# A change to a kernel

A Trainium2 kernel in raw Bass. Each change is traced through the code before it is run; then its result is given, and at the end why.

## The inputs

From the reference program:

~~~python
D_MODEL = 1024
BATCH = 1
SEQ = 256
DEPTH = 2
HEAD_DIM = 64
N_SB_HEADS = 12
SB_WIDTH = N_SB_HEADS * HEAD_DIM
N_MEM_HEADS = 4
MEM_WIDTH = N_MEM_HEADS * HEAD_DIM
MEM_TOKENS = 256
MIX_WIDTH = SB_WIDTH + MEM_WIDTH
POOL_WINDOWS = (2, 4, 8, 16)
N_POOL_GROUPS = len(POOL_WINDOWS)
POOL_WIDTH = SB_WIDTH
POOL_GROUP = POOL_WIDTH // N_POOL_GROUPS
D_FF = -(-8 * D_MODEL // (3 * 256)) * 256
SB_BLOCK = 128
N_A_LAYERS = DEPTH // 2
N_B_LAYERS = DEPTH - N_A_LAYERS
EPS = 1e-6
DEPTH_2 = 1
PLE_DIM = 256
RMS_EPS = 1e-6
A_HEAD_DIM = 64
A_HEADS = D_MODEL // 128
A_WIDTH = A_HEADS * A_HEAD_DIM
MOBA_BLOCK = 256
MOBA_TOPK = 3
Q_CHUNK = 16
REL_BUCKETS = 32
REL_MAX_EXACT = REL_BUCKETS // 2
REL_MAX_DIST = 128
B_HEAD_DIM = 64
B_HEADS = D_MODEL // 128
B_WIDTH = B_HEADS * B_HEAD_DIM
DECAY_RANK = 64
ICLR_RANK = 64
GN_EPS = 64e-5
A_COLS = 4 * A_WIDTH
RW_COLS = 4 * B_WIDTH + DECAY_RANK + ICLR_RANK
IN_COLS = A_COLS + RW_COLS + 2 * D_MODEL
_drawn_inputs = setup_inputs
def setup_inputs(seed=0):
    out = dict(first_inputs(seed))
    for name, value in second_inputs(seed + 1).items():
        if name != "x":
            out[name + "_2"] = value
    return out
def setup_inputs(seed=0):
    import zlib
    import numpy as np
    out = dict(_drawn_inputs(seed))
    spreads = {}
    factors = {'mem_norm': 8.0,
     'b_norm_mix': 6.059,
     'k_k_2': 13.474,
     'ln_x_b_2': 4.283,
     'kv_norm': 3.185,
     'b_norm_ffn': 4.811}
    for name, (base, spread) in spreads.items():
        noise = np.random.default_rng([zlib.crc32(name.encode()), seed]).standard_normal(out[name].shape)
        drawn = base * np.exp(spread * noise) if base else spread * noise
        out[name] = __import__('jax').numpy.asarray(drawn.astype(out[name].dtype))
    for name, factor in factors.items():
        out[name] = (out[name] * factor).astype(out[name].dtype)
    return out
~~~

## The kernel

This version passes the check below. Parts that the changes do not touch are left out, as marked.

~~~python
from contextlib import ExitStack
import numpy as np
import concourse.bass as bass
from concourse import mybir
from concourse.alu_op_type import AluOpType as ALU
ACT = mybir.ActivationFunctionType
F32 = mybir.dt.float32
F32R = mybir.dt.float32r
AX_X = mybir.AxisListType.X
P = 128
D = 1024
T = 256
KD = D // P
# ... lines 14 to 16 left out
FF = 2816
KF = FF // P
# ... lines 19 to 29 left out
U_GUA = 12
N_GU = KF
U_DNA = U_GUA + N_GU
# ... lines 33 to 55 left out
UNIT = 16 * P
DN_TILES = KF // 2
SLOTS = 4
# ... lines 59 to 61 left out
    for u0 in (U_DNA, U_DNB):
# ... lines 63 to 98 left out
def program(nc, io, out):
    ctx = ExitStack()
    with ctx:
        def sem(name):
            return ctx.enter_context(nc.semaphore(name))
        def sb(name, shape, dt=F32, scope=None):
            return (scope or ctx).enter_context(nc.sbuf_tensor(name, shape, dt))
        hi = sb("hi", [P, SLOTS, UNIT], F32R)
        arrival = ExitStack()
        raw = sb("raw", [P, SLOTS, UNIT], F32, arrival)
# ... lines 109 to 114 stand in the diff
        gfp = sb("gfp", [P, KD])
        fnsq = sb("fnsq", [P, KD])
        RS = sb("RS", [P, 2, T])
        RSC = sb("RSC", [P, 2, 2])
        RV = sb("RV", [P, T + 2])
        ACC = sb("ACC", [P, 2, T])
        SQT = sb("SQT", [P, 2, T])
        ident = sb("ident", [P, P])
        ones = sb("ones", [P, P])
        rows_ = ExitStack()
        PR = sb("PR", [P, 2, 2, T], F32, rows_)
        PTS = sb("PTS", [P, 2, 2, T], F32, rows_)
        rows_.close()
        YBH = sb("YBH", [P, 4, T], F32R)
        YBL = sb("YBL", [P, 4, T], F32R)
        MX = sb("MX", [P, 2, 2])
        NM = sb("NM", [P, 2, 2])
# ... lines 132 to 137 stand in the diff
        MV = sb("MV", [P, 2, 2, T], F32, block1)
        QM = sb("QM", [P, 2, T], F32, block1)
        nones = sb("nones", [P, P], F32, block1)
        ntri = sb("ntri", [P, P], F32, block1)
        before = sb("before", [P, 2 * P], F32, block1)
        notbefore = sb("notbefore", [P, 3 * P], F32, block1)
        GU = sb("GU", [P, 2, 2, T], F32, block1)
        SG = sb("SG", [P, 2, T], F32, block1)
        layer_a = ExitStack()
        MEM = sb("MEM", [P, KD, T], F32, layer_a)
        PADW = T + 16
        squares_ = ExitStack()
        SQ8 = sb("SQ8", [P, KD, T], F32, squares_)
        squares_.close()
# ... lines 152 to 156 left out
        layer_a.close()
        OH = GU[0:32, 0, 0, :]
        RB = SG[0:32, 0, 0:8]
        STAGE = GU[0:8, 1, :, :].rearrange("p a b -> p (a b)")
# ... lines 161 to 200 left out
        gram_a = ExitStack()
# ... lines 202 to 205 left out
        gram_a.close()
# ... lines 207 to 210 left out
        MB = sb("MB", [P, 2, 4, CHUNK], F32, mats)
        TOK = sb("TOK", [P, 3, 4, P], F32, mats)
        solve = ExitStack()
        RHS = sb("RHS", [P, 2, 4, P], F32, solve)
        solve.close()
        ST8 = sb("ST8", [P, 4, 2, HALF], F32, mats)
        GT = sb("GT", [P, 2, 2, HALF], F32, mats)
        MC = ACC[:, :, :].rearrange("p h (q c) -> p h q c", q=4)
        YQ = SQT
        mats.close()
# ... lines 221 to 236 stand in the diff
        eh_ready, el_ready = sem("eh_ready"), sem("el_ready")
        gate_in, silu_done, h_done = sem("gate_in"), sem("silu_done"), sem("h_done")
        sq_done, stat_done, rv_done, rs_done = sem("sq_done"), sem("stat_done"), sem("rv_done"), sem("rs_done")
        const_done = sem("const_done")
        plain_done = sem("plain_done")
        pool_chain, dve_chain, act_chain = sem("pool_chain"), sem("dve_chain"), sem("act_chain")
        att_logits, att_max, att_exp, att_norm = sem("att_logits"), sem("att_max"), sem("att_exp"), sem("att_norm")
        att_turned, att_copied, att_pv, att_out = sem("att_turned"), sem("att_copied"), sem("att_pv"), sem("att_out")
        pads_done, inv_done, pooled_done = sem("pads_done"), sem("inv_done"), sem("pooled_done")
        first_in, second_in, one_in = sem("first_in"), sem("second_in"), sem("one_in")
# ... lines 247 to 280 left out
        def over_units(eng, u0, n, body):
            if n >= 8:
                with eng.Fori(0, n // 4) as i:
                    for j in range(4):
                        body(i * 4 + (u0 + j), (u0 + j) % 4)
                done = n - n % 4
            else:
                done = 0
            for j in range(done, n):
                body(u0 + j, (u0 + j) % 4)
# ... lines 291 to 329 left out
        def twice(a):
            return a.unsqueeze(1).to_broadcast([P, 2, T])
# ... lines 332 to 355 left out
        first, then = recurrence(0), recurrence(1)
# ... lines 357 to 359 left out
        for p, at in enumerate((9, 13, 18, 22)):
# ... lines 361 to 408 left out
        GRAM_BANKS = ((NA, NB), (LOG1, TR), (LOG1, TR))
# ... lines 410 to 416 left out
        def _(sp):
# ... lines 418 to 423 left out
            def load(u, s, n):
                if not isinstance(u, int) or u >= SLOTS:
                    sp.wait_ge(unit_done, u - SLOTS + 1)
# ... lines 427 to 439 left out
            sp.dma_start(X[:, :, :], io["x"]).then_inc(x_in, 16)
# ... lines 441 to 443 left out
            for u0, n, off in ((4, U_DNA - 4, 0), (U_DNA, N_DN, U_DNA), (U_K, U_DNB - U_K, N_DN),
# ... lines 445 to 448 left out
                w = DN_TILES * P if n == N_DN else UNIT
# ... lines 450 to 454 left out
            for t0, t1 in ((0, 2), (2, 4), (4, 6), (6, 7), (7, 8)):
                sp.wait_ge(out_ready, t1)
                sp.dma_start(out[:, t0:t1, :], X[:, t0:t1, :]).then_inc(stored, 16)
            sp.wait_ge(stored, 80)
        @block.tensor
        def _(pe):
            def half_ready(u, half):
                pe.wait_ge(hi_ready, u * 2 + 1 + half)
                pe.wait_ge(lo_ready, u * 2 + 1 + half)
            def bank_free(g):
                if not isinstance(g, int) or g >= 2:
                    pe.wait_ge(evac_done, g - 1)
            def product(dst, wh, wl, xh, xl, first, last):
# ... lines 468 to 473 stand in the diff
                in_pieces = isinstance(u, int) and u == U_MEMA
                for m in range(2):
                    if in_pieces:
                        pe.wait_ge(piece_hi, m + 1)
                        pe.wait_ge(piece_lo, m + 1)
                    else:
                        half_ready(u, m)
                    for k in range(KD):
                        if in_pieces and k == KD // 2:
                            half_ready(u, m)
                        if ready is not None and m == 0:
                            ready(k)
                        c = slice((m * KD + k) * P, (m * KD + k + 1) * P)
                        last = product(PROJ[gp][:, m * T:(m + 1) * T], hi[:, slot, c], lo[:, slot, c],
                                       rh[:, k0 + k, :], rl[:, k0 + k, :], m == 0 and k == 0, k == KD - 1)
                last.then_inc(unit_done, 1)
            def tokens(u, s, g, gp, rh, rl, k0=0, between=None):
                slot = s
                bank_free(g)
                half_ready(u, 1 if between is None else 0)
                for i in range(2):
                    if between is not None and i == 1:
                        between()
                    for k in range(KD):
# ... lines 498 to 500 left out
                        wh, wl = (w[:, slot, k * T:(k + 1) * T] for w in (hi, lo))
# ... lines 502 to 505 left out
                last.then_inc(unit_done, 1)
            def from_x(base):
                def ready(k):
                    pe.wait_ge(xh_ready, base + k + 1)
                    pe.wait_ge(xl_ready, base + k + 1)
                return ready
            def from_e(base):
                def ready(k):
                    pe.wait_ge(eh_ready, base + k + 1)
                    pe.wait_ge(el_ready, base + k + 1)
# ... lines 516 to 524 left out
            def stats(n, cols):
                if n == 6:
                    pe.wait_ge(plain_done, 1)
                    pe.wait_ge(rv_done, 6)
                    nc.tensor.matmul(STAT[:, 0:T], ones[:, :], ACC[:, 0, :], start=True, stop=True,
                                     skip_group_check=True).then_inc(stat_done, 1)
                    return
                need(pe, rv_done, n)
                if n < 2:
                    pe.wait_ge(sums_done, n + 1)
                    last = nc.tensor.matmul(STAT[:, 0:T], ones[:, :], ACC[:, n, :], start=True, stop=True,
                                            skip_group_check=True)
# ... lines 537 to 545 left out
                if n == 7:
                    pe.wait_ge(y_sq, 4)
                    for m in (6, 7):
                        last = nc.tensor.matmul(STAT[:, 0:T], ones[:, :], SGT[:, m, :], start=False, stop=(m == 7),
                                                skip_group_check=True)
# ... lines 551 to 556 left out
            def simple(rh, rl, k0, ready, kind=channels):
                def unit(u):
                    g = first_group(u)
                    if kind is channels:
                        channels(u, u % 4, g, g % 2, rh, rl, k0, ready(u))
                    else:
                        tokens(u, u % 4, g, g % 2, rh, rl, k0)
# ... lines 564 to 580 left out
            def half(u, n):
# ... lines 582 to 585 left out
                if u in V_UNITS:
                    for k in range(KD):
# ... lines 588 to 590 left out
                        wh, wl = (w[:, u % 4, k * T:(k + 1) * T] for w in (hi, lo))
# ... lines 592 to 594 left out
                else:
                    half_ready(u, n)
                    for k in range(KD):
                        c = slice((n * KD + k) * P, (n * KD + k + 1) * P)
                        last = product(dst, hi[:, u % 4, c], lo[:, u % 4, c], HH[:, 8 + k, :], HL[:, 8 + k, :],
                                       n == 0 and k == 0, k == KD - 1)
                if n == 1:
                    last.then_inc(unit_done, 1)
            def out_part(j, m, n0, n1):
                u = U_OUTB + j
                g = first_group(u)
                if n0 == 0 and m == 0:
                    bank_free(g)
                if n0 == 0:
                    half_ready(u, m)
                for n in range(n0, n1):
                    pe.wait_ge(mh_ready, 8 + n + 1)
                    pe.wait_ge(ml_ready, 8 + n + 1)
                    t = tile_of(n)
                    c = slice((m * KD + t) * P, (m * KD + t + 1) * P)
                    last = product(PROJ[g % 2][:, m * T:(m + 1) * T], hi[:, u % 4, c], lo[:, u % 4, c],
                                   HH[:, t, :], HL[:, t, :], m == 0 and n == 0, n == 7)
                if m == 1 and n1 == 8:
                    last.then_inc(unit_done, 1)
# ... lines 619 to 628 stand in the diff
                def half(u, s):
                    h = (s - u0) % 2
                    turn = ((s - u0) % 4) // 2
                    if h == 0:
                        g = (u - u0) // 2 + g0 if isinstance(u, int) else None
                        if g is not None:
                            bank_free(g)
                        else:
                            pe.wait_ge(evac_done, half_i[0] * 2 + (g0 + turn - 1))
                    if h == 1:
                        pe.wait_ge(hl_ready, N_GU * (layer + 1))
                    for k in range(DN_TILES):
                        if k == 0:
                            half_ready(u, 0)
                        if k == 6:
# ... lines 644 to 651 stand in the diff
                with pe.Fori(0, N_DN // 4) as i:
                    half_i[0] = i
                    for j in range(4):
                        half(i * 4 + (u0 + j), (u0 + j) % 4)
            def first_k(u):
                return from_x(16) if u == U_K else None
            def operands(g):
                layer, h = divmod(g, 4)
                q = HALF * (h % 2)
                return (QM[q:q + HALF, h // 2, :], MK[q:q + HALF, layer, h // 2, :],
                        lambda sj: MV[:, layer, sj, h * HALF:(h + 1) * HALF], q)
            def logits(g):
                if g % 2:
                    return
                pe.wait_ge(evac_done, first_group(U_IN) + 1)
# ... lines 667 to 675 left out
            def turn(g):
# ... lines 677 to 695 left out
            def grouped(b):
# ... lines 697 to 711 left out
                bank = (LOG[0], LOG[1], OUTP[0])[b]
# ... lines 713 to 723 left out
            def blogits(g):
                if g == 5:
                    return
                pe.wait_ge(evac_done, first_group(M_UNITS[0]) + 1)
                pe.wait_ge(rv_done, 4)
                pe.wait_ge(att_copied, {4: 4, 6: 5, 7: 7}[g])
                both = (4, 5) if g == 4 else (g,)
# ... lines 731 to 735 left out
                last.then_inc(att_logits, len(both))
# ... lines 737 to 753 left out
            def sbz(h):
                pe.wait_ge(evac_done, first_group(max(Q_UNITS[h // 4], K_UNITS[h // 4])) + 1)
# ... lines 756 to 760 left out
                for own in (True, False):
                    for n in (h, h + 1):
                        q = HALF * (n % 2)
                        Q, K = QT[q:q + HALF, n // 2, :], KT[q:q + HALF, n // 2, :]
                        if own:
                            nc.tensor.matmul(z_bank(n)[:, 0:P], K[:, P:T], Q[:, P:T], start=True, stop=False,
                                             skip_group_check=True)
                        else:
                            last = nc.tensor.matmul(z_bank(n)[:, P:3 * P], K[:, 0:P], Q, start=False, stop=False,
                                                    skip_group_check=True)
                last.then_inc(sb_z, 2)
            def sbcum(h):
# ... lines 773 to 775 left out
                nc.tensor.matmul(z[:, 2 * P:3 * P], nones[:, :], s[:, 0:P], start=False, stop=True,
                                 skip_group_check=True).then_inc(sb_cum, 1)
            def sbpv(pair):
                pe.wait_ge(sb_wt, 2 * pair + 2)
                pe.wait_ge(evac_done, first_group(V_UNITS[pair // 2]) + 1)
                bank = out_bank(f"s{pair}")
                for sj in range(2):
                    for h in (2 * pair, 2 * pair + 1):
                        q = HALF * (h % 2)
                        W, c = WT[:, h % 2, :], slice(h * HALF, (h + 1) * HALF)
                        if sj == 0:
                            nc.tensor.matmul(bank[q:q + HALF, 0:T], V[:, 0, c], W[:, P:3 * P], start=True, stop=False,
                                             skip_group_check=True)
                        else:
                            last = nc.tensor.matmul(bank[q:q + HALF, P:T], V[:, 1, c], W[:, 0:P], start=False, stop=True,
                                                    skip_group_check=True)
# ... lines 792 to 812 left out
            def fill(u, half, part=None):
                g = first_group(u)
                ks = range(KD) if part is None else range(part * KD // 2, (part + 1) * KD // 2)
                first = not part
# ... lines 817 to 826 left out
                elif U_VA <= u < U_ZA:
# ... lines 828 to 831 left out
                    for k in ks:
                        xh, xl = (r[:, k, half * P:(half + 1) * P] for r in (XH, XL))
                        wh, wl = (w[:, u % 4, k * T:(k + 1) * T] for w in (hi, lo))
# ... lines 835 to 846 left out
                if half == 1 and part != 0:
                    last.then_inc(unit_done, 1)
# ... lines 849 to 860 left out
            def unit_lr(u):
# ... lines 862 to 869 left out
                last.then_inc(unit_done, 1)
# ... lines 871 to 915 left out
            def mlog(p):
                pe.wait_ge(evac_done, first_group(U_KA + 1) + 1)
# ... lines 918 to 936 left out
            def mpv(p):
# ... lines 938 to 940 left out
                pe.wait_ge(evac_done, first_group(U_VA + 1) + 1)
# ... lines 942 to 948 left out
            A_, B_, C_ = NA, NB, NC
# ... lines 950 to 962 left out
            def grams(g, wave):
# ... lines 964 to 967 left out
                banks = GRAM_BANKS[wave]
# ... lines 969 to 978 left out
                for n, operands_ in enumerate(pairs):
                    for q in range(4):
                        for par in range(2):
                            for hh in range(2):
# ... lines 983 to 987 left out
                                if n == len(pairs) - 1 and q == 3 and par == 1:
                                    last.then_inc(filled[banks[hh]], 1)
# ... lines 990 to 1087 left out
            def sa(g):
                banks = (C_, LOG1)
# ... lines 1090 to 1092 left out
                for c in range(4):
# ... lines 1094 to 1096 left out
                    for ctl in range(2):
                        for hh in range(2):
# ... lines 1099 to 1101 left out
                            if c == 3 and ctl == 1:
                                last.then_inc(filled[banks[hh]], 1)
            def state(g):
                banks = (B_, A_)
# ... lines 1106 to 1117 left out
            def yt(g):
                banks = (B_, A_)
# ... lines 1120 to 1122 left out
                def local(w, x, done):
                    for q in range(4):
                        for hh in range(2):
                            for par in range(2):
# ... lines 1127 to 1129 left out
                                if done and q == 3 and hh == 1:
                                    last.then_inc(filled[banks[par]], 1)
# ... lines 1132 to 1147 left out
            def pair_of(u0, groups, ready):
                for k0, k1 in groups:
                    for u in (u0, u0 + 1):
# ... lines 1151 to 1161 left out
                        if k1 == KD:
                            last.then_inc(unit_done, 1)
            def out2_first():
                pair_of(U_OUT2, ((0, 6), (6, 8)), from_x(40))
            def eup(j):
# ... lines 1167 to 1170 left out
                rows(U_EUP, first_group(U_EUP) + j, 4 * j, 2, PH, PL).then_inc(part_done if j < 3 else unit_done, 1)
            def unit_pb(u):
# ... lines 1173 to 1181 left out
                last.then_inc(unit_done, 1)
# ... lines 1183 to 1185 left out
            def unit_egate(u):
# ... lines 1187 to 1192 left out
                elif u == U_EGATE + 3:
                    g = first_group(u)
                    bank_free(g)
                    for m in range(2):
# ... lines 1197 to 1201 left out
                        last.then_inc(half_out if m == 0 else unit_done, 1)
# ... lines 1203 to 1221 left out
        def _(act):
            def split_hi(u, s, n):
# ... lines 1224 to 1230 left out
                nc.scalar.activation(hi[:, s, 0:h], raw[:, s, 0:h], ACT.Copy).then_inc(hi_ready, 1)
                if isinstance(u, int) and u == 1:
                    act.wait_ge(loaded[s], 16)
                nc.scalar.activation(hi[:, s, h:n], raw[:, s, h:n], ACT.Copy).then_inc(hi_ready, 1)
# ... lines 1235 to 1255 left out
            def split_tile(dst, src, gain, ready):
                kw = {"scale": gain} if gain is not None else {}
                nc.scalar.activation(dst, src, ACT.Copy, **kw).then_inc(ready, 1)
# ... lines 1259 to 1265 left out
            def mem_in_():
                nc.scalar.preload_act_table_set("sqrt_and_others")
                w = UNIT // 4
                def upper(n, into):
                    c = slice(n * w, (n + 1) * w)
                    nc.scalar.activation(hi[:, 0, c], raw[:, 0, c], ACT.Copy).then_inc(into, 1)
# ... lines 1272 to 1290 left out
            def x_square():
                act.wait_ge(sums_done, 1)
                nc.scalar.activation(SQ8[:, :, :], X[:, :, :], ACT.Square).then_inc(squared, 1)
            def unit_mv(u):
                g = first_group(u)
                act.wait_ge(rs_done, 1)
                act.wait_ge(unit_done, u + 1)
                act.wait_ge(evac_done, g)
                for i in range(2):
                    last = nc.scalar.activation(MV[:, 0 if u == 1 else 1, i, :], PROJ[g % 2][:, i * T:(i + 1) * T], ACT.Copy,
                                                scale=RSC[:, 0, i:i + 1])
                last.then_inc(evac_done, 1)
# ... lines 1303 to 1306 left out
            def x_in_():
                act.wait_ge(x_in, 16)
                for k in range(KD):
                    split_tile(XH[:, k, :], X[:, k, :], vec[:, VEC["a_norm_mix"] + k:VEC["a_norm_mix"] + k + 1], xh_ready)
            def unit_out(u):
                layer = 0 if u < U_GUA else 1
                j = u - (U_OUTA, U_OUTB)[layer]
                if layer == 0 or j > 1:
                    ahead(u)
                gain = VEC[("a_norm_ffn", "b_norm_ffn")[layer]]
                for m in (2 * j, 2 * j + 1):
                    act.wait_ge(x_done, 16 * layer + m + 1)
                    split_tile(XH[:, m, :], X[:, m, :], vec[:, gain + m:gain + m + 1], xh_ready)
            def gu(u0):
                layer = 0 if u0 == U_GUA else 1
                m0 = N_GU * layer
                def step(u, s, n):
                    split_hi(u + AHEAD, (s + AHEAD) % 4, n)
                    hidden(u, s)
                def hidden(u, s):
                    g = s % 2
                    act.wait_ge(gate_in, u + (1 + m0 - u0))
                    nc.scalar.activation(SG[:, g, :], GU[:, g, 0, :], ACT.Silu).then_inc(silu_done, 1)
                    act.wait_ge(h_done, u + (1 + m0 - u0))
                    m = u - u0
                    dst = HH[:, m, :] if isinstance(m, int) else HH[:, bass.ds(m, 1), :]
                    src = GU[:, g, 1, :] if isinstance(m, int) else GU[:, g, 1:2, :]
                    nc.scalar.activation(dst, src, ACT.Copy).then_inc(hh_ready, 1)
                split_hi(u0 + AHEAD, (u0 + AHEAD) % 4, UNIT)
                rstd(2 + 2 * layer, False)
                hidden(u0, u0 % 4)
                loop_units(u0 + 1, N_GU - 6, lambda u, s: step(u, s, UNIT))
                for u in range(u0 + N_GU - 5, u0 + N_GU):
                    step(u, u % 4, width(u + AHEAD))
            def down(u0):
                layer = 0 if u0 == U_DNA else 1
                def half(u, s, n, m):
                    if n:
                        split_hi(u + AHEAD, (s + AHEAD) % 4, n)
                    if (s - u0) % 2 == 1:
                        act.wait_ge(x_done, m + (8 + 16 * layer + 1))
                        if isinstance(m, int):
                            dst, src, gain = XH[:, m, :], X[:, m, :], gains[:, m:m + 1]
                        else:
                            dst, src, gain = (a[:, bass.ds(m, 1)] if a is gains else a[:, bass.ds(m, 1), :]
                                              for a in (XH, X, gains))
                        nc.scalar.activation(dst, src, ACT.Copy, scale=gain).then_inc(xh_ready, 1)
                c = VEC["kv_norm"]
                gains = vec[:, c:c + KD] if layer == 0 else gfp[:, :]
# ... lines 1356 to 1363 left out
            def esplit(part):
                c = VEC["b_norm_mix"]
                act.wait_ge(unit_done, U_K)
# ... lines 1367 to 1381 left out
            def turn(g):
                act.wait_ge(att_turned, g + 1)
                need(act, att_pv, g - 1)
                nc.scalar.activation(PTS[:, g % 2, :, :], TRA[:, :].rearrange("p (a b) -> p a b", a=2),
                                     ACT.Copy).then_inc(att_copied, 1)
            def pv(g):
                if g % 2:
                    act.wait_ge(att_pv, g + 1)
                    t = SBT + (g % 4) // 2
                    nc.scalar.activation(HH[:, t, :], OUTP[(g // 2) % 2][:, 0:T], ACT.Copy).then_inc(mh_ready, 1)
            def grouped(b):
                act.wait_ge(grouped_done, b + 1)
                bank = (LOG[0], LOG[1], OUTP[0])[b]
# ... lines 1395 to 1400 left out
            def half(u, n):
# ... lines 1402 to 1405 left out
                nc.scalar.activation(hi[:, v % 4, n * h:(n + 1) * h], raw[:, v % 4, n * h:(n + 1) * h],
                                     ACT.Copy).then_inc(hi_ready, 1)
# ... lines 1408 to 1417 left out
            def bturn(g):
                act.wait_ge(att_turned, g + 1)
                need(act, att_pv, g - 1)
                nc.scalar.activation(PTS[:, g % 2, :, :], memory_bank(g)[:, :].rearrange("p (a b) -> p a b", a=2),
                                     ACT.Copy).then_inc(att_copied, 1)
            def bpv(g):
                if g % 2:
                    act.wait_ge(att_pv, g + 1)
                    n = PAIRS.index(f"m{(g - 4) // 2}")
                    nc.scalar.activation(HH[:, tile_of(n), :], OUTP[n % 2][:, 0:T], ACT.Copy).then_inc(mh_ready, 1)
# ... lines 1428 to 1440 left out
            def sbpv(pair):
                act.wait_ge(sb_pv, 2 * pair + 2)
                n = PAIRS.index(f"s{pair}")
                nc.scalar.activation(HH[:, tile_of(n), :], OUTP[n % 2][:, 0:T], ACT.Copy).then_inc(mh_ready, 1)
# ... lines 1445 to 1451 left out
            def split_half(u, half):
                if u < N_UNITS:
# ... lines 1454 to 1456 left out
                    nc.scalar.activation(hi[:, u % 4, half * h:(half + 1) * h], raw[:, u % 4, half * h:(half + 1) * h],
                                         ACT.Copy).then_inc(hi_ready, 1)
# ... lines 1459 to 1478 left out
            def shift(part):
                a, b = (4 * part, 4 * part + 4) if part < 4 else (16, 17)
                act.wait_ge(evac_done, first_group(SHIFTS[part]) + 1)
# ... lines 1482 to 1545 left out
            def mturn(h):
# ... lines 1547 to 1550 left out
                nc.scalar.activation(PTS[:, h % 2, :, :], ps[b][:, :].rearrange("p (a b) -> p a b", a=2),
                                     ACT.Copy).then_inc(taken[b], 1)
            pv_count = {}
            def mpv(p):
# ... lines 1555 to 1557 left out
                nc.scalar.activation(YAH[:, p, :], ZA[:, p, :], ACT.Copy).then_inc(yah_ready, 1)
            def tok(g, kind):
                b = TOK_BANK[kind]
                full(b)
                if kind < 3:
                    nc.scalar.activation(TOK[:, kind, :, :], ps[b][:, :].rearrange("p (q c) -> p q c", q=4),
                                         ACT.Copy).then_inc(taken[b], 1)
                else:
                    src = ps[b][:, :].rearrange("p (q h c) -> p h q c", q=4, h=2)
                    nc.scalar.activation(RHS[:, :, :, 0:HALF], src, ACT.Copy).then_inc(taken[b], 1)
            def grams(g, wave):
                skip(*GRAM_BANKS[wave], *((NC,) if wave == 0 else ()))
            def lv(g):
                full(LOG1)
                nc.scalar.activation(RHS[:, :, :, HALF:P], ps[LOG1][:, :].rearrange("p (h q c) -> p h q c", h=2, q=4),
                                     ACT.Copy).then_inc(taken[LOG1], 1)
# ... lines 1574 to 1577 left out
            def apply(g):
                full(NA)
                nc.scalar.activation(WU[:, 0, :, :], ps[NA][:, :].rearrange("p (q c) -> p q c", q=4),
                                     ACT.Copy).then_inc(taken[NA], 1)
                skip(NB)
                for par, b in enumerate((NC, TR)):
                    full(b)
                    nc.scalar.activation(MAT.rearrange("p l (i r) t -> p l i r t", r=2)[:, :, :, par, :],
                                         ps[b][:, 0:T].rearrange("p (l i t) -> p l i t", l=2, i=2),
                                         ACT.Copy).then_inc(taken[b], 1)
# ... lines 1588 to 1591 left out
            def yt(g):
                for par, b in enumerate((NB, NA)):
                    full(b)
                    y = KK[:, 2 * g:2 * g + 2, :].rearrange("p l (i r t) -> p l i r t", i=2, r=2)[:, :, :, par, :]
                    nc.scalar.activation(y, ps[b][:, 0:T].rearrange("p (l i t) -> p l i t", l=2, i=2),
                                         ACT.Copy).then_inc(taken[b], 1)
# ... lines 1598 to 1605 left out
            def gn4(g):
                act.wait_ge(yb_done, g + 1)
                act.wait_ge(filled[ST], pv_count[3])
                nc.scalar.activation(YBH[:, 2 * g:2 * g + 2, :], KK[:, 2 * g:2 * g + 2, :], ACT.Copy).then_inc(ybh_ready, 1)
# ... lines 1610 to 1624 left out
            def unit_out2(u):
                j = u - U_OUT2
                act.wait_ge(evac_done, first_group(u) + 1)
# ... lines 1628 to 1631 left out
            def eup(j):
# ... lines 1633 to 1635 left out
                else:
                    act.wait_ge(unit_done, U_EUP + 1)
                act.wait_ge(evac_done, g + j)
                nc.scalar.activation(E[:, 2 * j:2 * j + 2, :], PROJ[(g + j) % 2][:, :].rearrange("p (a b) -> p a b", a=2),
                                     ACT.Copy).then_inc(evac_done, 1)
# ... lines 1641 to 1651 left out
            def unit_egate(u):
# ... lines 1653 to 1657 left out
                if j < 3:
                    act.wait_ge(unit_done, u + 1)
                    bank = PROJ[g % 2][:, :].rearrange("p (a b) -> p a b", a=2)
                    nc.scalar.activation(SIG[:, j % 2, :, :], bank, ACT.Sigmoid).then_inc(sig_done, 2)
                    return
                for m in range(2):
                    if m == 0:
                        act.wait_ge(half_out, 1)
                    else:
                        act.wait_ge(unit_done, u + 1)
# ... lines 1668 to 1685 left out
        def _(dve):
# ... lines 1687 to 1713 left out
            def scaled(u, dst, n, factor=None, then=True):
                dve.wait_ge(unit_done, u + 1)
# ... lines 1716 to 1718 left out
                if factor is None:
                    nc.vector.tensor_tensor(dst, src, r, ALU.mult).then_inc(evac_done, 1)
                else:
                    nc.vector.scalar_tensor_tensor(dst, src, factor, r, ALU.mult, ALU.mult).then_inc(evac_done, 1)
                if then:
                    ahead(u)
            def mem_in_():
                w = UNIT // 4
                def lower_weight(n, after, count, into):
                    c = slice(n * w, (n + 1) * w)
                    dve.wait_ge(after, count)
                    nc.vector.tensor_tensor(lo[:, 0, c], raw[:, 0, c], hi[:, 0, c].bitcast(F32), ALU.subtract).then_inc(into, 1)
                def tiles(k0, k1):
                    for k in range(k0, k1):
                        dve.wait_ge(eh_ready, k + 1)
                        c = VEC["mem_norm"] + k
                        lower(HL[:, 8 + k, :], MEM[:, k, :], vec[:, c:c + 1], HH[:, 8 + k, :]).then_inc(el_ready, 1)
# ... lines 1736 to 1741 left out
            def sum_of(n):
# ... lines 1743 to 1747 left out
                nc.vector.tensor_tensor(ACC[:, n, :], SQ8[:, 0, :], SQ8[:, 1, :], ALU.add).then_inc(sums_done, 1)
            def x_in_():
                for k in range(KD):
                    dve.wait_ge(xh_ready, k + 1)
                    c = VEC["a_norm_mix"] + k
                    lower(XL[:, k, :], X[:, k, :], vec[:, c:c + 1], XH[:, k, :]).then_inc(xl_ready, 1)
# ... lines 1754 to 1766 left out
            def unit_mk(u):
# ... lines 1768 to 1770 left out
                else:
                    dve.wait_ge(evac_done, first_group(u))
# ... lines 1773 to 1775 left out
            def values(u, dst, n, then=True):
                dve.wait_ge(unit_done, u + 1)
                for i in range(2):
                    last = nc.vector.tensor_scalar(dst(i), bank_of(u)[:, i * T:(i + 1) * T], RSC[:, n % 2, i:i + 1], None, ALU.mult)
                last.then_inc(evac_done, 1)
# ... lines 1781 to 1791 left out
            def pool(j):
# ... lines 1793 to 1795 left out
                def add(dst, src, by, t0, t1):
# ... lines 1797 to 1799 left out
                dve.wait_ge(evac_done, first_group(u) + 1)
# ... lines 1801 to 1815 left out
            def grouped(b):
                bank = (LOG[0], LOG[1], OUTP[0])[b]
                for t in (2 * b, 2 * b + 1):
                    dve.wait_ge(mh_ready, 2 * b + 3)
                    c = VEC["a_scale"] + t
                    lower(HL[:, t, :], bank[:, (t % 2) * T:(t % 2 + 1) * T], vec[:, c:c + 1], HH[:, t, :]).then_inc(ml_ready, 1)
                dve.wait_ge(ml_ready, 2 * b + 3)
                dve.sem_inc(grouped_free, 1)
            def unit_out(u):
                layer = 0 if u < U_GUA else 1
                j = u - (U_OUTA, U_OUTB)[layer]
                if layer == 0 and j == 0:
                    dve.wait_ge(x_in, 16)
                    dve.wait_ge(evac_done, first_group(u))
                dve.wait_ge(unit_done, u + 1)
                src = bank_of(u).rearrange("p (a b) -> p a b", a=2)
                nc.vector.tensor_tensor(X[:, 2 * j, :], X[:, 2 * j, :], src[:, 0, :], ALU.add).then_inc(x_done, 1)
                nc.vector.tensor_tensor(X[:, 2 * j + 1, :], X[:, 2 * j + 1, :], src[:, 1, :], ALU.add).then_inc(x_done, 1)
                dve.wait_ge(x_done, 16 * layer + 2 * j + 2)
                dve.sem_inc(evac_done, 1)
                if j > 0:
                    xlower(layer, 2 * j - 2 if j < 3 else 6)
                if layer == 0 or j > 1:
                    ahead(u)
                if j == 2:
                    xlower(layer, 4)
            def xlower(layer, m0):
                gain = VEC[("a_norm_ffn", "b_norm_ffn")[layer]]
                for m in (m0, m0 + 1):
                    dve.wait_ge(xh_ready, 8 + 16 * layer + m + 1)
                    lower(XL[:, m, :], X[:, m, :], vec[:, gain + m:gain + m + 1], XH[:, m, :]).then_inc(xl_ready, 1)
            def gu(u0):
                layer = 0 if u0 == U_GUA else 1
                m0 = N_GU * layer
                g0 = first_group(u0)
                if layer == 0:
# ... lines 1852 to 1862 stand in the diff
                    nc.vector.tensor_tensor(GU[:, b, 1, :], GU[:, b, 1, :], SG[:, b, :], ALU.mult).then_inc(h_done, 1)
                    dve.wait_ge(hh_ready, u + (1 + m0 - u0))
                    m = u - u0
                    if isinstance(m, int):
                        d, a, c = HL[:, m, :], GU[:, b, 1, :], HH[:, m, :]
                    else:
                        d, a, c = HL[:, bass.ds(m, 1), :], GU[:, b, 1:2, :], HH[:, bass.ds(m, 1), :]
                    nc.vector.tensor_tensor(d, a, c.bitcast(F32), ALU.subtract).then_inc(hl_ready, 1)
                def step(u, s, n):
                    hidden_in(u, s)
                    split_lo(u + AHEAD, (s + AHEAD) % 4, n)
                    hidden_out(u, s)
                split_lo(u0 + AHEAD, (u0 + AHEAD) % 4, UNIT)
                rstd(2 + 2 * layer, False)
                dve.wait_ge(rs_done, 3 + 2 * layer)
                hidden_in(u0, u0 % 4)
                hidden_out(u0, u0 % 4)
                over_units(dve, u0 + 1, N_GU - 6, lambda u, s: step(u, s, UNIT))
                for u in range(u0 + N_GU - 5, u0 + N_GU):
                    step(u, u % 4, width(u + AHEAD))
            def down(u0):
                layer = 0 if u0 == U_DNA else 1
                g0 = first_group(u0)
                c = VEC["kv_norm"]
                gains = vec[:, c:c + KD] if layer == 0 else gfp[:, :]
                def tile(a, m):
                    if isinstance(m, int):
                        return a[:, m:m + 1] if a is gains else a[:, m:m + 1, :]
                    return a[:, bass.ds(m, 1)] if a is gains else a[:, bass.ds(m, 1), :]
                def half(u, s, n, m):
                    odd = (s - u0) % 2 == 1
                    turn = ((s - u0) % 4) // 2
# ... lines 1895 to 1902 stand in the diff
                    if n and not late:
                        split_lo(u + AHEAD, (s + AHEAD) % 4, n)
                    if odd:
                        dve.wait_ge(xh_ready, m + (16 + 16 * layer + 1))
                        nc.vector.scalar_tensor_tensor(tile(XL, m), tile(X, m), tile(gains, m), tile(XH, m).bitcast(F32),
                                                       ALU.mult, ALU.subtract).then_inc(xl_ready, 1)
                    if n and late:
                        split_lo(u + AHEAD, (s + AHEAD) % 4, n)
                with dve.Fori(0, N_DN // 4 - 1) as i:
                    for j in range(4):
                        half(i * 4 + (u0 + j), (u0 + j) % 4, DN_TILES * P, i * 2 + j // 2)
# ... lines 1914 to 1927 left out
            def esplit(part):
                c = VEC["b_norm_mix"]
                for k in range(4 * part, 4 * part + 4):
                    dve.wait_ge(eh_ready, 8 + k + 1)
                    lower(HL[:, 8 + k, :], X[:, k, :], vec[:, c + k:c + k + 1], HH[:, 8 + k, :]).then_inc(el_ready, 1)
# ... lines 1933 to 1946 left out
            def pv(g):
                if g % 2:
# ... lines 1949 to 1951 left out
                    lower(HL[:, t, :], OUTP[(g // 2) % 2][:, 0:T], None, HH[:, t, :]).then_inc(ml_ready, 1)
                    dve.wait_ge(ml_ready, count)
                    dve.sem_inc(att_out, 1)
# ... lines 1955 to 1976 left out
            def lower_pair(pair):
# ... lines 1978 to 1980 left out
                lower(HL[:, t, :], OUTP[n % 2][:, 0:T], None, HH[:, t, :]).then_inc(ml_ready, 1)
                dve.wait_ge(ml_ready, 8 + n + 1)
                dve.sem_inc(sb_out, 1)
# ... lines 1984 to 1992 left out
            def sbcum(h):
                dve.wait_ge(sb_cum, h + 1)
                nc.vector.tensor_tensor(SP[:, h % 2, :], z_bank(h)[:, 0:3 * P], notbefore[:, :], ALU.add).then_inc(sb_arg, 1)
# ... lines 1996 to 2015 left out
            def rw_first():
# ... lines 2017 to 2019 left out
                nc.vector.tensor_scalar(rest[:, 17:21], vec[:, b:b + 4], -1.0, 1.0, ALU.mult, ALU.add).then_inc(rest_done, 1)
# ... lines 2021 to 2027 left out
            def take(u, dst, factor=None):
                dve.wait_ge(unit_done, u + 1)
# ... lines 2030 to 2033 left out
                ins.then_inc(evac_done, 1)
# ... lines 2035 to 2052 left out
            def fill(u, half, part=None):
# ... lines 2054 to 2062 left out
                elif u < U_ZA:
                    j = u - U_VA
                    dve.wait_ge(unit_done, u + 1)
# ... lines 2066 to 2068 left out
                    last.then_inc(evac_done, 1)
                elif u < U_GATE:
                    j = u - U_ZA
                    take(u, ZA[:, 2 * j:2 * j + 2, :])
                    dve.wait_ge(evac_done, g + 1)
                    dve.sem_inc(za_in, 1)
                elif u < U_PA:
                    j = u - U_GATE
                    take(u, SGT[:, 2 * j:2 * j + 2, :])
                    dve.wait_ge(evac_done, g + 1)
                    dve.sem_inc(gates_in, 1)
                else:
                    if half == 0:
                        part_end()
                    else:
                        dve.wait_ge(unit_done, u + 1)
# ... lines 2085 to 2087 left out
                    nc.vector.tensor_tensor(a, halves(PROJ[(g + half) % 2][:, :]), a, ALU.mult).then_inc(evac_done, 1)
            def unit_lr(u):
                dve.wait_ge(unit_done, u + 1)
                nc.vector.tensor_tensor(C[:, 16, 1:], bank_of(u)[:, 0:T], RS[:, 1, :], ALU.mult).then_inc(evac_done, 1)
                ahead(u)
            shifts = [0]
            def shift(part):
                a, b = (4 * part, 4 * part + 4) if part < 4 else (16, 17)
                dve.wait_ge(evac_done, first_group(SHIFTS[part]) + 1)
# ... lines 2097 to 2161 left out
            def madd(h):
# ... lines 2163 to 2167 left out
                nc.vector.tensor_tensor(PR[:, e, :, :], halves(ps[b][:, :]), BI[:, e, :, ::-1],
                                        ALU.add).then_inc(taken[b], 1)
# ... lines 2170 to 2184 left out
            def mpv(p):
# ... lines 2186 to 2190 left out
                dve.sem_inc(taken[b], 1)
# ... lines 2192 to 2201 left out
            def grams(g, wave):
# ... lines 2203 to 2210 left out
                if wave == 0:
# ... lines 2212 to 2218 left out
                    nc.vector.tensor_tensor(flat(MM), flat(MM), mask("eye", 8), ALU.add).then_inc(inverse_done, 1)
            def lv(g):
                skip(LOG1)
            def level_y(g, lvl):
# ... lines 2223 to 2228 left out
                nc.vector.tensor_copy(MM.rearrange("p h q c -> p h (q c)"), both[:, :, T:2 * T]).then_inc(taken[NA], 1)
            def level_n(g, lvl):
# ... lines 2231 to 2233 left out
                nc.vector.tensor_tensor(NN.rearrange("p h q c -> p h (q c)"), NN.rearrange("p h q c -> p h (q c)"), both[:, :, T:2 * T],
                                        ALU.add).then_inc(taken[NA], 1)
# ... lines 2236 to 2251 left out
            def scan(g, c):
# ... lines 2253 to 2256 left out
                dve.sem_inc(taken[b], 1)
            def sa(g):
                for hh, b in enumerate((NC, LOG1)):
                    full(b)
                    nc.vector.tensor_tensor(SAO[:, hh, :, :], quarters(ps[b][:, 0:T]), WU[:, hh, :, HALF:P],
                                            ALU.add).then_inc(taken[b], 1)
            def yt(g):
                skip(NB, NA)
            def gn(g):
                y = KK[:, 2 * g:2 * g + 2, :]
                full(GN)
                nc.vector.scalar_tensor_tensor(y, halves(ps[GN][:, :]), -1.0 / HALF, y, ALU.mult, ALU.add).then_inc(taken[GN], 1)
                dve.wait_ge(taken[GN], fills[GN])
                nc.vector.tensor_tensor(YQ[:, :, :], y, y, ALU.mult).then_inc(gn_sq, 1)
            def gn2(g):
                full(GN)
                nc.vector.tensor_scalar(NR[:, 0:8], ps[GN][:, 0:8], 1.0 / HALF, GN_EPS, ALU.mult, ALU.add).then_inc(taken[GN], 1)
# ... lines 2274 to 2292 left out
            def unit_pb(u):
                g = first_group(u)
                for half in range(2):
# ... lines 2296 to 2298 left out
                    else:
                        dve.wait_ge(unit_done, u + 1)
# ... lines 2301 to 2554 left out
~~~

## The check

Each version is built for the chip and then run in the instruction-level simulator with its race detector on. The run must end, and the outputs must be finite and agree with the reference within bounds. A version can fail by a data race, a semaphore race, a deadlock, NaN or inf, wrong values, a read of memory that it has not written, or a refusal by the build. The simulator fills memory that was never written with NaN and refuses most reads of bytes that still belong to an earlier tile. The race detector takes semaphore waits and drains, with what follows from them, as order. Queue order serves between TensorE's matmuls and transposes, except in the row-tile case below; on another engine it does not order a compute instruction's write after an earlier compute instruction's read, whatever the distance. It also counts as data races, when nothing orders them, two engines on one PSUM bank and 32-partition quadrant, reads included; two matmuls from different row tiles of one tiling mode into one bank and quadrant; and two Pool instructions in which different Q7 cores both read or both write the same 16 partitions, the cores being counted from each operand's start partition. A wait on an engine's compute instruction covers its earlier compute instructions. Most reads of SBUF or PSUM bytes last written under another tensor's name are refused, padding included.

## Change 1, to the kernel above

~~~diff
--- before.py
+++ after.py
@@ -109,6 +109,9 @@
         arrival.close()
         lo = sb("lo", [P, SLOTS, UNIT], F32R)
         X = sb("X", [P, KD, T])
+        overlay = ExitStack()
+        X2 = sb("X2", [P, 2, KD, T], F32R, overlay)
+        overlay.close()
         XH = sb("XH", [P, KD, T], F32R)
         XL = sb("XL", [P, KD, T], F32R)
         vec = sb("vec", [P, N_VEC])
@@ -132,6 +135,9 @@
         SM = sb("SM", [P, 2, 2])
         RC = sb("RC", [P, 2, 2])
         block1 = ExitStack()
+        overlay = ExitStack()
+        H2 = sb("H2", [P, 2, KF, T], F32R, overlay)
+        overlay.close()
         HH = sb("HH", [P, KF, T], F32R, block1)
         HL = sb("HL", [P, KF, T], F32R, block1)
         MK = sb("MK", [P, 2, 2, T], F32, block1)
@@ -221,16 +227,21 @@
         late = ExitStack()
         SIG = sb("SIG", [P, 2, 2, T], F32, late)
         late.close()
-        ps = [ctx.enter_context(nc.psum_tensor(f"ps{i}", [P, 512], F32)) for i in range(6)]
+        front = ctx.enter_context(nc.psum_tensor("ps01", [P, 2, 512], F32))
+        ps = [front[:, 0, :], front[:, 1, :]]
+        ps += [ctx.enter_context(nc.psum_tensor(f"ps{i}", [P, 512], F32)) for i in range(2, 6)]
         both = ctx.enter_context(nc.psum_tensor("ps67", [P, 2, 512], F32))
         ps += [both[:, 0, :], both[:, 1, :]]
         PROJ, STAT, LOG, TRA, OUTP = ps[0:2], ps[2], ps[3:5], ps[5], ps[6:8]
+        DOWN = OUTP
+        GATE_UP = (both, front)
         loaded = [sem(f"loaded{i}") for i in range(SLOTS)]
         vecs_in, x_in, mem_in, group_in = sem("vecs_in"), sem("x_in"), sem("mem_in"), sem("group_in")
         hi_ready, lo_ready = sem("hi_ready"), sem("lo_ready")
         unit_done = sem("unit_done")
         evac_done = sem("evac_done")
         x_done = sem("x_done")
+        x_part = sem("x_part")
         xh_ready, xl_ready = sem("xh_ready"), sem("xl_ready")
         mh_ready, ml_ready = sem("mh_ready"), sem("ml_ready")
         hh_ready, hl_ready = sem("hh_ready"), sem("hl_ready")
@@ -468,6 +479,9 @@
                 nc.tensor.matmul(dst, wh, xh, start=first, stop=False, skip_group_check=True)
                 nc.tensor.matmul(dst, wh, xl, start=False, stop=False, skip_group_check=True)
                 return nc.tensor.matmul(dst, wl, xh, start=False, stop=last, skip_group_check=True)
+            def wide_product(bank, wh, wl, x, first, last):
+                nc.tensor.matmul(bank[:, 0:T], wl, x[:, 0, :], start=first, stop=False, skip_group_check=True)
+                return nc.tensor.matmul(bank, wh, x, start=False, stop=last, skip_group_check=True)
             def channels(u, s, g, gp, rh, rl, k0=0, ready=None):
                 slot = s
                 bank_free(g)
@@ -619,10 +633,21 @@
             def gu(u0):
                 layer = 0 if u0 == U_GUA else 1
                 g0 = first_group(u0)
-                channels(u0, u0 % 4, g0, g0 % 2, XH, XL, 0, from_x(8 + 16 * layer))
+                ready = from_x(8 + 16 * layer)
+                def unit(u, s):
+                    bank_free(u + (g0 - u0))
+                    for m in range(2):
+                        half_ready(u, m)
+                        for k in range(KD):
+                            if m == 0 and isinstance(u, int) and u == u0:
+                                ready(k)
+                            c = slice((m * KD + k) * P, (m * KD + k + 1) * P)
+                            last = wide_product(GATE_UP[(s - u0) % 2][:, m, :], hi[:, s, c], lo[:, s, c], X2[:, :, k, :],
+                                                k == 0, k == KD - 1)
+                    last.then_inc(unit_done, 1)
+                unit(u0, u0 % 4)
                 stats(2 + 2 * layer, False)
-                over_units(pe, u0 + 1, N_GU - 1, lambda u, s: channels(
-                    u, s, u + (g0 - u0), (g0 + (s - u0)) % 2, XH, XL))
+                over_units(pe, u0 + 1, N_GU - 1, unit)
             def down(u0):
                 layer = 0 if u0 == U_DNA else 1
                 g0 = first_group(u0)
@@ -644,8 +669,8 @@
                             half_ready(u, 1)
                         c = slice(k * P, (k + 1) * P)
                         t = h * DN_TILES + k
-                        last = product(PROJ[(g0 + turn) % 2][:, 0:T], hi[:, s, c], lo[:, s, c],
-                                       HH[:, t, :], HL[:, t, :], h == 0 and k == 0, h == 1 and k == DN_TILES - 1)
+                        last = wide_product(DOWN[turn], hi[:, s, c], lo[:, s, c], H2[:, :, t, :],
+                                            h == 0 and k == 0, h == 1 and k == DN_TILES - 1)
                     last.then_inc(unit_done, 1)
                 pe.wait_ge(hl_ready, N_GU * layer + DN_TILES)
                 half_i = [None]
@@ -1852,11 +1877,12 @@
                     dve.wait_ge(table_stored, 16)
                 def hidden_in(u, s):
                     dve.wait_ge(unit_done, u + 1)
-                    src = PROJ[(g0 + (s - u0)) % 2][:, :].rearrange("p (a b) -> p a b", a=2)
-                    nc.vector.tensor_tensor(GU[:, s % 2, :, :], src, twice(RS[:, 0, :]),
+                    banks = GATE_UP[(s - u0) % 2]
+                    nc.vector.tensor_tensor(GU[:, s % 2, :, :], banks[:, :, 0:T], banks[:, :, T:2 * T],
+                                            ALU.add).then_inc(evac_done, 1)
+                    dve.wait_ge(evac_done, u + (g0 - u0 + 1))
+                    nc.vector.tensor_tensor(GU[:, s % 2, :, :], GU[:, s % 2, :, :], twice(RS[:, 0, :]),
                                             ALU.mult).then_inc(gate_in, 1)
-                    dve.wait_ge(gate_in, u + (1 + m0 - u0))
-                    dve.sem_inc(evac_done, 1)
                 def hidden_out(u, s):
                     b = s % 2
                     dve.wait_ge(silu_done, u + (1 + m0 - u0))
@@ -1895,8 +1921,10 @@
                     count = m + (8 + 16 * layer + 1)
                     if odd:
                         dve.wait_ge(unit_done, u + 1)
-                        src = PROJ[(g0 + turn) % 2][:, 0:T].rearrange("p (a b) -> p a b", a=1)
-                        nc.vector.tensor_tensor(tile(X, m), tile(X, m), src, ALU.add).then_inc(x_done, 1)
+                        upper, lower_ = (DOWN[turn][:, n * T:(n + 1) * T].rearrange("p (a b) -> p a b", a=1) for n in range(2))
+                        nc.vector.tensor_tensor(tile(X, m), tile(X, m), upper, ALU.add).then_inc(x_part, 1)
+                        dve.wait_ge(x_part, m + (8 * layer + 1))
+                        nc.vector.tensor_tensor(tile(X, m), tile(X, m), lower_, ALU.add).then_inc(x_done, 1)
                         dve.wait_ge(x_done, count)
                         dve.sem_inc(evac_done, 1)
                     late = isinstance(m, int) and m == KD - 1
~~~

### Trace

1. The hunks, in the diff's order.
 - X2: `[P, 2, KD, T]` F32R is entered in `overlay`, which closes before XH and XL are allocated.
 - H2: `[P, 2, KF, T]` F32R, handled likewise before HH and HL.
 - PSUM: `ps01` becomes one two-bank tensor `front`. `DOWN = OUTP`, `GATE_UP = (both, front)`, and a new semaphore `x_part`.
 - PE: `wide_product`, two matmuls in place of three, one of them 512 columns wide.
 - PE `gu`: a new `unit` that reads `X2[:, :, k, :]` and writes two banks of GATE_UP.
 - PE `down`: writes `DOWN[turn]` and reads `H2[:, :, t, :]`.
 - DVE `hidden_in`: an add of two PSUM ranges into GU carrying evac_done, then a multiply carrying gate_in.
 - DVE `down`: two adds into X, through x_part and x_done.

2. Placement of X2. Its size is 2·8·256·4 = 16384 bytes per partition. XH and XL are 8·256·4 = 8192 bytes each and are allocated in that order right after `overlay.close()`. If the released space is handed out again from its start, as intended, `X2[:, 0, k, :]` is XH tile k and `X2[:, 1, k, :]` is XL tile k. H2 is 2·22·256·4 = 45056 bytes, and HH and HL are 22528 each, so the intent is the same. The overlays add no bytes beyond what the pairs take, so no space question arises.

3. Accumulation in `wide_product`. Is the right half of the bank ever started? At k = 0 the first matmul writes `bank[:, 0:T]` with `start=first`. The Trainium skill's PSUM page says that such a matmul clears the bits of the whole 2 KiB bank over the written quadrants. The second matmul has `start=False`: columns 0 to 255 have their bit set and add wh·xh, while columns 256 to 511 have it clear and are overwritten with wh·xl. From k = 1 both halves add. Left plus right gives wl·xh + wh·xh + wh·xl, the same three terms as `product`. The arithmetic closes. The output is 512 fp32, exactly one bank, and the moving operand has 2·256 = 512 columns, within the limit.

4. Bank rotation in `gu`. Unit j writes GATE_UP[j % 2]: j = 0 uses `both`, j = 1 `front`, and j = 21 `front`. `bank_free(g)` waits for evac_done ≥ g − 1.
 - j = 1 waits for g0, so every earlier PROJ group is evacuated before `front` is overwritten.
 - j = 2 waits for g0 + 1, which is unit 0's add out of `both`.
 - j = 12, inside the loop, waits for g0 + 11, which is unit 10.
 - In `down`, turn 0 (bank 6) waits on its group minus one, which covers unit 20, the last user of `both`. Turn 1 covers unit 21 as well.
 The parity of `(s - u0) % 2` holds, since slots advance by one modulo 4. STAT is ps[2], in neither pair. The rotation closes.

5. evac_done in `hidden_in`. The add increments it when done with PSUM, and the DVE waits for `u + (g0 - u0 + 1)`, that is g + 1, before the multiply reads GU. One increment per unit replaces one `sem_inc` per unit, so the totals agree. gate_in still rises once per unit, and ACT waits for it before Silu. Reuse of GU[:, s % 2] is held against ACT's reads by the hh_ready wait in `hidden_out` two units earlier, and against the DVE's own subtract there by the evac_done wait of the unit between. This closes.

6. x_part in `down`. Layer 0, m = 0 waits for 1 and m = 7 for 8; layer 1, m = 0 waits for 9 and m = 7 for 16. One increment per odd half gives 8 per layer. The second add reads X only after the first completes, and x_done still follows it. Each add has one PSUM operand and X from SBUF. This closes.

7. Operands of the added DVE instruction in `hidden_in`: `tensor_tensor(GU[...], banks[:, :, 0:T], banks[:, :, T:2 * T], ALU.add)`. Both `both` and `front` are PSUM, so this takes two tensor inputs from PSUM. The Trainium skill's PSUM page allows one, and says that the second is read as zeros with no error reported. That would drop the wh·xl term on the chip. It could also be a refusal at build, but "report no error" speaks against a refusal being certain. It is a real fault; its form depends on whether the builder or simulator enforces the rule. The adds in step 6 do not share it.

8. Who writes X2? `split_tile(XH[:, m, :], ...)` on ACT writes under the name XH, and `lower(XL[:, m, :], ...)` on DVE writes under XL. No printed line writes X2; the diff adds no such line. The first read is in `unit(u0, u0 % 4)`: `x[:, 0, :]` with x = `X2[:, :, 0, :]`. Is it ordered? `ready(0)` waits for xh_ready and xl_ready at 8 + 16·layer + 1, so the bytes are in place and no race arises.

9. Does order suffice? The check states that most reads of bytes last written under another tensor's name are refused. At the first matmul of unit u0, X2 tile 0 lies over bytes that ACT last wrote as XH. The second matmul also covers bytes last written as XL. Is there a passing pattern that does the same? `raw` and `lo` share space, but `raw` is written by the load and read as `raw`, and `lo` is written before being read as `lo`. `OH`, `RB`, `STAGE` and `MC` are views of their own tensors, with the name kept. So those reads do not excuse this one. If the allocator had instead placed X2 elsewhere, its bytes would still never be written as X2. The read is refused either way.

10. H2 repeats the fault: HH is written by ACT in `hidden` and HL by DVE in `hidden_out`, while `down` reads `H2[:, :, t, :]`. The hl_ready waits order the bytes, but the name differs. It comes later than X2.

11. Ranking. If the build does not object to the two PSUM inputs of step 7, the run reaches the first `gu` unit of layer 0, where PE reads X2 before any `hidden_in` can execute. That read is refused on every schedule. Lost low-order terms could only show afterwards. A refusal by the build over step 7 is the main rival. The forecast is a refused read of X2 bytes written under XH.

Verdict before the run: it reads memory that it has not written, or goes out of bounds (chance of passing: 5 in 100).

### Result

The version was refused by the build.

~~~text
AssertionError: tensor_tensor: in0 and in1 cannot both be in PSUM; an instruction reads at most one non-scalar input from PSUM (copy one to SBUF first)
  line 2382, in _: run({
  line 426, in run: handlers[name](*args)
  line 1904, in gu: hidden_in(u0, u0 % 4)
  line 1881, in hidden_in: nc.vector.tensor_tensor(GU[:, s % 2, :, :], banks[:, :, 0:T], banks[:, :, T:2 * T],
~~~

## Trying a fix

Step 7 found this fault: the assertion on `in0` and `in1` at line 1881 is the `hidden_in` add of two PSUM ranges, which needs one range copied to SBUF under its own wait. Steps 8 to 10 found the misnamed X2 and H2 reads behind it, mended here too.

~~~diff
--- before.py
+++ after.py
@@ -110,9 +110,7 @@
         lo = sb("lo", [P, SLOTS, UNIT], F32R)
         X = sb("X", [P, KD, T])
-        overlay = ExitStack()
-        X2 = sb("X2", [P, 2, KD, T], F32R, overlay)
-        overlay.close()
-        XH = sb("XH", [P, KD, T], F32R)
-        XL = sb("XL", [P, KD, T], F32R)
+        X2 = sb("X2", [P, 2, KD, T], F32R)
+        XH = X2[:, 0, :, :]
+        XL = X2[:, 1, :, :]
         vec = sb("vec", [P, N_VEC])
         gfp = sb("gfp", [P, KD])
@@ -136,9 +134,7 @@
         RC = sb("RC", [P, 2, 2])
         block1 = ExitStack()
-        overlay = ExitStack()
-        H2 = sb("H2", [P, 2, KF, T], F32R, overlay)
-        overlay.close()
-        HH = sb("HH", [P, KF, T], F32R, block1)
-        HL = sb("HL", [P, KF, T], F32R, block1)
+        H2 = sb("H2", [P, 2, KF, T], F32R, block1)
+        HH = H2[:, 0, :, :]
+        HL = H2[:, 1, :, :]
         MK = sb("MK", [P, 2, 2, T], F32, block1)
         MV = sb("MV", [P, 2, 2, T], F32, block1)
@@ -243,4 +239,5 @@
         x_done = sem("x_done")
         x_part = sem("x_part")
+        gu_part = sem("gu_part")
         xh_ready, xl_ready = sem("xh_ready"), sem("xl_ready")
         mh_ready, ml_ready = sem("mh_ready"), sem("ml_ready")
@@ -1879,5 +1876,7 @@
                     dve.wait_ge(unit_done, u + 1)
                     banks = GATE_UP[(s - u0) % 2]
-                    nc.vector.tensor_tensor(GU[:, s % 2, :, :], banks[:, :, 0:T], banks[:, :, T:2 * T],
+                    nc.vector.tensor_copy(GU[:, s % 2, :, :], banks[:, :, T:2 * T]).then_inc(gu_part, 1)
+                    dve.wait_ge(gu_part, u + (1 + m0 - u0))
+                    nc.vector.tensor_tensor(GU[:, s % 2, :, :], banks[:, :, 0:T], GU[:, s % 2, :, :],
                                             ALU.add).then_inc(evac_done, 1)
                     dve.wait_ge(evac_done, u + (g0 - u0 + 1))
~~~

The add now takes one PSUM input, and `gu_part` rises once per unit, 22 per layer, matching its wait. `evac_done` still follows both reads of the banks. XH, XL, HH and HL become views of X2 and H2, so writes and wide reads share a name at the same byte total. The risks are a left-out line that needs one of them as a tensor rather than a view, and one more semaphore; both look small. Chance of passing: 82 in 100.

The patched version passed the check.

The run confirms that the one-PSUM-input add builds and that the check then passes; the patched version was not run on a chip. The patch cures the refusal and keeps the wide products, at the cost of one more DVE copy and one more wait per unit, on the one new semaphore `gu_part`; the add's read of GU needs that wait. The hunks that turn XH, XL, HH and HL into views passed with the rest, and no run tested them alone.

## Why change 1 failed

The PSUM page of the Trainium skill decides the case: a VectorE instruction may take at most one tensor input from PSUM, and the builder asserts it. Before the change `hidden_in` multiplied one PSUM range by RS, which lies in SBUF, so the rule held.

For X2 and H2 the check's own rule is that most reads of bytes last written under another tensor's name are refused. Before the change PE read XH, XL, HH and HL under the names they were written by. No run showed that refusal.

On a chip. The build refuses this version, so no program exists and nothing reaches a chip.

The trace in hindsight. Step 7 found the cause but then wrote "It could also be a refusal at build, but 'report no error' speaks against a refusal being certain." That phrase describes the chip, so it is no evidence about the builder. The check's own list of failures names a refusal by the build, and both operands are visibly PSUM tensors. The assertion was not printed before the run, but a known operand rule broken by static operands pointed to the build.

Step 11 then ranked the read of X2 first by run order. A build refusal comes before every simulated event, so step 7's fault had to lead.

The fault of steps 8 to 10 stands in the printed code, since X2 and H2 had no writer under their own names, but no run reached it. The patched version mends it together with the first fault, so its pass does not show what that read alone would have done. The counts in steps 4 to 6 hold on recount.

To carry over. When a change gives a VectorE instruction two tensor inputs, check which memory each lies in; at most one may be in PSUM, and pointer scalars do not count. In a tensor_tensor, two in PSUM stop the build, so rank that above any fault that only a run can show.
